# A change to a kernel

A Trainium2 kernel in raw Bass. Each change is traced through the code before it is run; then its result is given, and at the end why.

## The inputs

From the reference program:

~~~python
D_MODEL = 1024
BATCH = 1
SEQ = 256
DEPTH = 1
HEAD_DIM = 64
DIL_GROUPS = ((128, 1), (512, 4), (2048, 16))
N_DIL_GROUPS = 3
A_HEADS_PER_GROUP = 4
A_HEADS = N_DIL_GROUPS * A_HEADS_PER_GROUP
A_WIDTH = A_HEADS * HEAD_DIM
A_OUT = A_HEADS_PER_GROUP * HEAD_DIM
SB_HEADS = 8
SB_WIDTH = SB_HEADS * HEAD_DIM
BLOCK = 128
ROPE_THETA = 10000.0
MEM_LEN = 256
X_HEADS = 4
X_HEAD_DIM = 128
X_WIDTH = X_HEADS * X_HEAD_DIM
D_FF = ((8 * D_MODEL // 3 + 127) // 128) * 128
CONV_WIDTH = 3
EPS = 1e-6
IN_COLS = 3 * A_WIDTH + 3 * SB_WIDTH + 2 * D_MODEL
DEPTH_2 = 2
CHUNK = 64
D_POOL = D_MODEL // 4
POOL_WINDOWS = (2, 4, 8, 16)
N_POOL_GROUPS = len(POOL_WINDOWS)
POOL_GROUP = D_POOL // N_POOL_GROUPS
D_GMLP = 3 * D_MODEL // 8
GMLP_HEADS = 4
GMLP_HEAD_DIM = D_GMLP // GMLP_HEADS
GMLP_BLOCK = 128
D_CONV = D_MODEL - D_POOL - D_GMLP
CONV_WIDTH_2 = 31
D_MIX = D_POOL + D_GMLP + D_CONV
D_IN = D_POOL + 2 * D_GMLP + 2 * D_CONV
D_FF_2 = 2816
N_EXPERTS = 8
TOP_K = 2
def setup_inputs(seed=0):
    out = dict(first_inputs(seed))
    for name, value in second_inputs(seed + 1).items():
        if name != "x":
            out[name + "_2"] = value
    return out
def setup_inputs(seed=0):
    import zlib
    import numpy as np
    out = dict(_drawn_inputs(seed))
    spreads = {}
    factors = {'b_gate': 8.0,
     'ln_x_g': 4.219,
     'ln_mem_g': 7.967,
     'ln_ffn_g': 6.452,
     'conv_b': 8.0,
     'gm_norm_g_2': 3.542,
     'conv_ln_b_2': 3.648,
     'conv_pw_b_2': 2.989}
    for name, (base, spread) in spreads.items():
        noise = np.random.default_rng([zlib.crc32(name.encode()), seed]).standard_normal(out[name].shape)
        drawn = base * np.exp(spread * noise) if base else spread * noise
        out[name] = __import__('jax').numpy.asarray(drawn.astype(out[name].dtype))
    for name, factor in factors.items():
        out[name] = (out[name] * factor).astype(out[name].dtype)
    return out
~~~

## The kernel

This version passes the check below. Parts that the changes do not touch are left out, as marked.

~~~python
from contextlib import ExitStack
import numpy as np
import concourse.bass as bass
from concourse import mybir
F = mybir.dt.float32
FR = mybir.dt.float32r
I32 = mybir.dt.int32
ALU = mybir.AluOpType
ACT = mybir.ActivationFunctionType
AX = mybir.AxisListType.X
CAP = 128
NEG = -1.0e30
EPS = 1e-6
# ... lines 14 to 20 stand in the diff
    PCOL[_name] = _n
    _n += _k
NPRM = _n
# ... lines 24 to 26 left out
CCOL = {}
# ... lines 28 to 32 left out
def shape_constants(cap):
# ... lines 34 to 49 left out
        for b, (tb, sb) in enumerate(((0, 0), (1, 0), (1, 1))):
# ... lines 51 to 57 left out
    band = np.zeros((128, 4, 384))
# ... lines 59 to 66 left out
    c["iota"] = np.tile(np.where(p < cap, p, -5000)[None, :], (128, 1))
# ... lines 68 to 70 left out
    c["eidx"] = np.tile(e[None, :] * 1.0, (128, 1))
    return np.concatenate([np.asarray(c[n], np.float32).reshape(128, k) for n, k in CONSTS], axis=1)
class Queue:
    def __init__(self, sem):
        self.sem, self.n, self.items, self.seen = sem, 0, [], {}
    def wait(self, *waits):
# ... lines 77 to 85 left out
    def op(self, fn, *waits, inc=True):
        self.wait(*waits)
# ... lines 88 to 105 left out
class Count:
    def __init__(self, sem):
        self.sem, self.n = sem, 0
# ... lines 109 to 112 left out
    def __init__(self, banks):
        self.aps, self.free, self.order, self.at = banks, [[] for _ in banks], list(range(len(banks))), 0
    def use(self, order):
        self.order, self.at = list(order), 0
    def take(self):
        b = self.order[self.at % len(self.order)]
        self.at += 1
        return b
def program(nc, x, mem, consts, w, out, cap):
    ctx = ExitStack()
    with ctx:
        def sem(name):
            return ctx.enter_context(nc.semaphore(name))
        def at(name, shape, off, dt=F):
            n = int(np.prod(shape[1:])) * 4
            assert off + n <= nc.sbuf_usable_end, (name, off, n)
            return nc.alloc_sbuf_tensor_at(name, shape, dt, offset=off)
        arena = nc.sbuf_bytes_remaining() if callable(nc.sbuf_bytes_remaining) else nc.sbuf_bytes_remaining
        base = nc.sbuf_usable_end - arena
        base += -base % 32
        KB = 1024
# ... lines 134 to 138 left out
        X = at("X", [128, 2, 1024], b0)
        RAH = at("RAH", [128, 2048], b0 + 8 * KB, FR)
        RAL = at("RAL", [128, 2048], b0 + 16 * KB, FR)
        RBH = at("RBH", [128, 2048], b0 + 24 * KB, FR)
        RBL = at("RBL", [128, 2048], b0 + 32 * KB, FR)
        b0 += 40 * KB
        cb = at("cb", [128, 256], b0)
        prm = at("prm", [128, 512], b0 + KB)
        sm = at("sm", [128, 256], b0 + 3 * KB)
        ph = b0 + 4 * KB
        ident, ones = cb[:, 0:128], cb[:, 128:256]
        banks = [ctx.enter_context(nc.psum_tensor(f"bank{i}", [128, 512], F)) for i in range(8)]
        ps = Banks(banks)
        pe, act, dve, pool, sp = (Queue(sem(n)) for n in ("s_pe", "s_act", "s_dve", "s_pool", "s_sp"))
        engines = [pe, act, dve, pool]
        def fence():
            toks = [q.now() for q in engines]
            for q in engines:
                q.wait(*[t for t in toks if t[1]])
# ... lines 158 to 160 left out
        def load(dst, src, *waits, eng=None):
# ... lines 162 to 166 left out
            q.wait(before if before[1] else None, *waits)
            q.items.append(lambda e: e.dma_start(dst, src).then_inc(c.sem, 16))
# ... lines 169 to 172 left out
        def add(key, ap, k0, kc, n0, n):
            plan.append((key, rows(ap, k0, kc, n0, n), kc, n))
# ... lines 175 to 243 left out
        class Weights:
            def __init__(self):
                self.slots = [(r, Count(sem(f"s_raw{i}")), []) for i, r in enumerate(raw)]
# ... lines 247 to 256 left out
            def grow(self, tensors, fenced):
                for i, r in enumerate(tensors):
                    self.slots.append((r, Count(sem(f"s_rawx{len(self.slots)}")), list(fenced)))
# ... lines 260 to 304 left out
            def release(self, n, tok):
                self.released[n] = [tok]
            def ahead(self, depth=2):
                while self.split <= min(self.taken + depth, self.limit - 1):
                    self.do_split()
        sp.dma_inc = {}
        def pcol(name, i):
            c = PCOL[name] + i
            return prm[:, c:c + 1]
# ... lines 314 to 319 left out
                def f(e):
                    for q, (a, b) in enumerate(kcs):
                        last = product(e, q, a, b)
                    return last
# ... lines 324 to 342 left out
        nAH, nAL, nBH, nBL = k8(RAH), k8(RAL), k8(RBH), k8(RBL)
# ... lines 344 to 352 left out
        norm_r = []
# ... lines 354 to 381 left out
        def stat(q, slot, tb):
            return sm[:, 32 * q + slot + tb:32 * q + slot + tb + 1]
# ... lines 384 to 410 left out
                def f(e, b=b, k=k):
                    for tb in range(2):
                        last = e.transpose(banks[b][:, tb * 128:tb * 128 + 128],
                                           scr[:, tb, k * 128:(k + 1) * 128], ident)
                    return last
# ... lines 416 to 421 left out
        def norm_T(src, scr, gname, g0, H, L, slot, *waits):
            ts = norm_rows(src, scr, slot, *waits)
            got = norm_cols(scr, ts, gname, g0, H, L, *waits)
            W.ahead(1)
            return got
# ... lines 427 to 429 left out
        M = at("M", [128, 2, 1024], ph + 60 * KB)
        junkM = at("junkM", [128, 2, 1024], base + 48 * KB + 40 * KB + 24 * KB)
        scr = at("scr", [128, 2, 1024], ph)
# ... lines 433 to 448 left out
        loads = param_loads(PARAMS[:2], 0, act)
        W = Weights()
# ... lines 451 to 459 left out
        def cload(t, first, last, eng=None):
            c0, c1_ = CCOL[first][0], sum(CCOL[last])
            return [load(t[:, 0:c1_ - c0], consts[:, c0:c1_], eng=eng)]
        c1 = at("c1", [128, 128 + 128 + 256 + 256 + 1152 + 384], ph + 50 * KB)
# ... lines 464 to 470 left out
        ts = norm_rows(X, scr, 0, lx, late=first_params)
        nx, tn = norm_cols(scr, ts, "ln_mix_g", 0, nAH, nAL, tprm)
        def other_params():
            b = ps.take()
            def f(e):
                for i in range(4):
                    last = e.transpose(banks[b][:, i * 128:(i + 1) * 128], stage[:, i, :], ident)
                return last
# ... lines 479 to 484 left out
        qB = at("qB", [128, 4, 256], ph + 18 * KB)
# ... lines 486 to 491 left out
        yTH = at("yTH", [128, 6, 256], ph + 60 * KB, FR)
        yTL = at("yTL", [128, 6, 256], ph + 66 * KB, FR)
        all8 = [(k, k) for k in range(8)]
        def evac(dst, src, *waits, eng=act):
            if eng is act:
                return act.op(lambda e: e.activation(dst, src, ACT.Copy), *waits)
            return dve.op(lambda e: e.tensor_copy(dst, src), *waits)
# ... lines 499 to 548 left out
        def put(dstf, toks):
            def g(tb, src, t):
                toks.append(evac(dstf(tb), src, t))
                return toks[-1]
            return g
        for _ in v_proj("va", 512, put(lambda tb: vA[:, tb, 0:512], va_t), nAH, nAL, nx):
            pass
        rope_finish()
        Wt = W.take("va2")
        for tb in range(2):
# ... lines 559 to 592 left out
        def attn_a():
# ... lines 594 to 596 left out
            for i in range(len(its) + 2):
                if i < len(its):
                    j, tb = its[i]
                    W_ = 128 * (tb + 1)
                    S = SC[i % 2]
# ... lines 602 to 721 left out
                        def f(e, b=b, l=l, n=n):
                            e.matmul(banks[b][:, 0:384], suf, l[:, n:n + 384], start=True, stop=False)
                            return e.matmul(banks[b][:, 128:256], ones, l[:, n + 256:n + 384], start=False,
                                            stop=True)
# ... lines 726 to 770 left out
        n1 = {}
        mixH, mixL = nBH, nBL
# ... lines 773 to 776 left out
        Wt = W.take("bra")
# ... lines 778 to 784 left out
        for s in range(4):
# ... lines 786 to 802 left out
            tm_ = dve.op(lambda e, pr=pr: e.tensor_tensor(pr[0], pr[0], pr[1], ALU.add), d)
            h, l = mixH[:, 2 * s:2 * s + 2, :], mixL[:, 2 * s:2 * s + 2, :]
            v = pr[0].rearrange("p (m n) -> p m n", m=2)
            ta = act.op(lambda e, h=h, v=v: e.activation(h, v, ACT.Copy), tm_, mixf)
# ... lines 807 to 809 left out
        def down_banks():
            ps.use(range(4, 8))
        def down(Wt, nH, nL, kcs, start, stop, *waits, by=None, acc=(0, 1, 2, 3)):
            got = []
            for i, b in enumerate(acc):
                half = i % 2
                got.append(tstat(Wt, banks[b][:, :], nH, nL, i // 2, kcs, (512 * half, 512 * half + 512),
                                 start, stop, ps.free[b] if start else None, *waits, by=by))
            return got
        def add_down(t, acc=(0, 1, 2, 3)):
            done = ([], [])
            for i, b in enumerate(acc):
                half = i % 2
                xs = X[:, i // 2, 512 * half:512 * half + 512]
                done[i // 2].append(dve.op(lambda e, xs=xs, b=b: e.tensor_tensor(xs, xs, banks[b][:, :],
# ... lines 825 to 848 stand in the diff
        mixd = [mixed[2], mixed[3]]
        for i in range(4 + 2):
            if i < 4:
                b = ps.take()
                def f(e, b=b, i=i):
                    for tb in range(2):
                        last = e.matmul(banks[b][:, 256 * tb:256 * tb + 256], qB[:, i, tb * 128:tb * 128 + 128],
                                        kX[:, i, :], start=True, stop=True)
                    return last
                t = pe.op(f, q_t[i], xk_t[i], ps.free[b])
                S = SC[i % 2]
# ... lines 860 to 865 left out
                ta = [act.op(lambda e, b=b, S=S, tb=tb, mx=mx, zz=zz: e.activation(
# ... lines 867 to 887 left out
            if i >= 2:
                q = i - 2
                b = ps.take()
                def f(e, b=b, q=q):
                    for mb in range(2):
                        last = e.matmul(banks[b][:, 0:256], vX[:, mb, q * 128:(q + 1) * 128],
                                        PT[q % 2][:, 256 * mb:256 * mb + 256], start=(mb == 0), stop=(mb == 1))
                    return last
                t = pe.op(f, st[("e", q)], xv_t, ps.free[b])
                st[("v", q)] = t
                g = split_from_psum(yTH[:, q, :], yTL[:, q, :], banks[b][:, 0:256], t)
                ps.free[b] = g
# ... lines 900 to 911 stand in the diff
        yg = at("yg", [128, 2, 384], ph + 18 * KB)
        gmrow = at("gmrow", [128, 384], ph + 21 * KB)
        wsr = at("wsr", [128, 4, 128], ph + 23 * KB)
        wsT = at("wsT", [128, 4, 128], ph + 25 * KB)
        pww = at("pww", [128, 3, 384], ph + 27 * KB)
        plw = at("plw", [128, 2, 64], ph + 32 * KB)
        band = at("band", [128, 4, 384], ph + 50 * KB)
        hc = at("hc", [128, 3, 288], ph + 35 * KB)
# ... lines 920 to 923 left out
        sgc = at("sgc", [128, 3, 256], ph + 56 * KB)
        py = at("py", [128, 2, 256], ph + 59 * KB)
        at_rows = at("at_rows", [128, 2, 256], ph + 61 * KB)
        diag = at("diag", [128, 31, 128], base + 112 * KB)
        rt = at("rt", [128, 8, 8], ph + 72 * KB)
        rtH = at("rtH", [128, 8, 8], ph + 72 * KB + 256, FR)
        rtL = at("rtL", [128, 8, 8], ph + 72 * KB + 512, FR)
        c2 = at("c2", [128, 328], ph + 73 * KB)
        def row_load(dst, vec, n, *waits):
            return load(dst, vec.rearrange("(a n) -> a n", a=1).broadcast_to([128, n]), *waits)
        def layer_loads(l, *waits):
            a = [row_load(gmrow[:, :], w["gm_norm_g_2"][l], 384, *waits),
                 load(wsr[:, :, :], w["gm_ws_2"][l].rearrange("h i j -> i h j"), *waits),
                 load(pww[:, :, :], w["conv_pw_w_2"][l].rearrange("(c p) n -> p c n", p=128), *waits)]
            for q in range(2):
# ... lines 939 to 993 stand in the diff
                            ev[1] = dve.op(lambda e, G=G, V=V, Y=Y: e.tensor_tensor(
                                Y[:, :, :], G[:, :, :], V[:, :, :], ALU.mult), last, ev[0], gfree[i % 2])
# ... lines 996 to 998 left out
                    ta = act.op(lambda e, h=h, yf=yf: e.activation(h, yf, ACT.Copy), ev[1], hfree[i % 4])
                    tl = dve.op(lambda e, h=h, l=l, yf=yf: e.tensor_tensor(l, yf, h.bitcast(F), ALU.subtract), ta)
                    gfree[i % 2] = [ta, tl]
                    hT[i] = ([ta, tl], h.rearrange("p (m t) -> p m t", m=2), l.rearrange("p (m t) -> p m t", m=2))
# ... lines 1003 to 1031 stand in the diff
            def tap(u, k):
                return hc[:, u, 2 + k:258 + k], prm[:, dwc + u + 3 * k:dwc + u + 3 * k + 1]
            def taps():
# ... lines 1035 to 1045 left out
                        tc[u] = t[u]
                        yield
            dve_taps = taps()
# ... lines 1049 to 1089 stand in the diff
            cat = {}
            pooled = []
            for m in range(2):
# ... lines 1093 to 1107 left out
                def f(e, b=b, tb=tb):
                    for h in range(4):
                        last = e.matmul(banks[b][:, 96 * h:96 * h + 96], wsT[:, h, :],
                                        vn[:, tb, 96 * h:96 * h + 96], start=True, stop=True)
                    return last
# ... lines 1113 to 1121 left out
            def f(e, b=b):
                for k in range(31):
                    last = e.matmul(banks[b][:, 0:256], diag[:, k, :], hc[:, 0, 2 + k:258 + k],
                                    start=(k == 0), stop=(k == 30))
                return last
# ... lines 1127 to 1133 left out
                def f(e, b=b, m=m):
                    for q in range(2):
                        last = e.matmul(banks[b][64 * q:64 * q + 64, 0:256], plw[64 * q:64 * q + 64, m, :],
                                        py[64 * q:64 * q + 64, m, :], start=True, stop=True)
                    return last
# ... lines 1139 to 1156 left out
                def f(e):
                    for u in range(3):
                        last = e.matmul(banks[b][:, 0:256], ones, src[:, u, :], start=(u == 0), stop=(u == 2))
                    return last
# ... lines 1161 to 1193 left out
            def f(e, b=b):
                for tb in range(2):
                    last = e.matmul(banks[b][:, 128 * tb:128 * tb + 128], ones, rs[:, tb, 0:128],
                                    start=True, stop=True)
                return last
            t = pe.op(f, t, ps.free[b])
            rstd = banks[b][:, 0:256]
            ts = []
            for u in range(3):
                t1 = dve.op(lambda e, u=u: e.tensor_tensor(dd[:, u, :], dd[:, u, :], rstd, ALU.mult), t)
                ts.append(act.op(lambda e, u=u: e.activation(sq[:, u, :], dd[:, u, :], ACT.Silu,
                                                             bias=pcol("conv_ln_b_2", 3 * l + u),
                                                             scale=pcol("conv_ln_g_2", 3 * l + u)), t1))
# ... lines 1207 to 1211 left out
            for u in range(3):
# ... lines 1213 to 1226 left out
                cat[5 + u] = [ta_, tl]
            if l == 1:
# ... lines 1229 to 1287 stand in the diff
        Pm = [at(f"Pm{i}", [128, 2, 128], ph + 18 * KB + KB * i, FR) for i in range(2)]
        Pt = [at(f"Pt{i}", [128, 256], ph + 20 * KB + KB * i, FR) for i in range(2)]
        hTH = [at(f"hTH{i}", [128, 512], ph + 22 * KB + 4 * KB * i, FR) for i in range(2)]
        hTL = [at(f"hTL{i}", [128, 512], ph + 24 * KB + 4 * KB * i, FR) for i in range(2)]
        yH = at("yH", [128, 1024], ph + 30 * KB, FR)
        yL = at("yL", [128, 1024], ph + 34 * KB, FR)
# ... lines 1294 to 1301 stand in the diff
        def f(e, b=b):
            for k in range(8):
                last = mm3(e, banks[b][0:8, 0:256], rtH[:, k, :], rtL[:, k, :], nBH[:, k, :], nBL[:, k, :],
                           k == 0, k == 7)
            return last
# ... lines 1307 to 1310 left out
        ps.free[b] = [t]
        trow = scale_rows(scr, None, tx, lg, tn)
        b = ps.take()
        def f(e, b=b):
            for tb in range(2):
                last = e.transpose(banks[b][:, 8 * tb:8 * tb + 8], lgT[0:8, 128 * tb:128 * tb + 128],
                                   ident[0:8, 0:8])
            return last
# ... lines 1319 to 1322 left out
        L = rr[:, 0:16].rearrange("p (t e) -> p t e", t=2)
        gate = rr[:, 16:32].rearrange("p (t e) -> p t e", t=2)
        sel = rr[:, 32:48].rearrange("p (t e) -> p t e", t=2)
        pos = rr[:, 48:64].rearrange("p (t e) -> p t e", t=2)
        num = rr[:, 64:72]
        A4 = rr[:, 128:256].rearrange("p (t e j) -> p t e j", t=2, e=8)
# ... lines 1329 to 1336 stand in the diff
        t1 = dve.op(lambda e: e.tensor_tensor(A4, lj, le, ALU.is_gt), t)
        t2 = dve.op(lambda e: e.tensor_tensor(B4, lj, le, ALU.is_equal), t)
# ... lines 1339 to 1350 left out
        tp = pe.op(f, tsel, lc2, ps.free[b])
# ... lines 1352 to 1364 left out
        ps.free[b] = [t]
# ... lines 1366 to 1376 left out
        misc.free = ps.free
        misc.use([2, 3])
        def experts(jobs, posof, gateof, ready0):
            chunks = [(j, i) for j in range(jobs) for i in range(7)]
            st = {}
            gfree = {}
# ... lines 1383 to 1392 left out
                def f(e):
                    for tb in range(2):
                        last = e.transpose(banks[b][:, 128 * tb:128 * tb + 128], p[:, tb, :].bitcast(F), ident)
                    return last
# ... lines 1397 to 1523 left out
        tx = experts(8, lambda j, tb: pos[:, tb, j:j + 1], lambda j, tb: gate[:, tb, j:j + 1], [tpos, tgate])
# ... lines 1525 to 1531 left out
        W.limit = len(plan)
# ... lines 1533 to 1557 left out
        sp.wait(tjobs)
# ... lines 1559 to 1566 left out
        def branch(q, inner, n0, n1, dmas):
            def f(e):
# ... lines 1569 to 1573 left out
                with e.Else():
                    if n1 > n0:
                        e.wait_ge(q.sem, n0)
                        e.sem_inc(q.sem, n1 - n0)
# ... lines 1578 to 1587 left out
        junk = at("junk", [128, 2, 1024], ph + 22 * KB)
        t = scale_rows(X, 6, tx, tx2, lgf, junk=junk)
        s_out = Count(sem("s_out"))
        for tb in range(2):
# ... lines 1592 to 1636 left out
~~~

## The check

Each version is built for the chip and then run in the instruction-level simulator with its race detector on. The run must end, and the outputs must be finite and agree with the reference within bounds. A version can fail by a data race, a semaphore race, a deadlock, NaN or inf, wrong values, a read of memory that it has not written, or a refusal by the build. The simulator fills memory that was never written with NaN and refuses most reads of bytes that still belong to an earlier tile. The race detector takes semaphore waits and drains, with what follows from them, as order. Queue order serves between TensorE's matmuls and transposes, except in the row-tile case below; on another engine it does not order a compute instruction's write after an earlier compute instruction's read, whatever the distance. It also counts as data races, when nothing orders them, two engines on one PSUM bank and 32-partition quadrant, reads included; two matmuls from different row tiles of one tiling mode into one bank and quadrant; and two Pool instructions in which different Q7 cores both read or both write the same 16 partitions, the cores being counted from each operand's start partition. A wait on an engine's compute instruction covers its earlier compute instructions. Most reads of SBUF or PSUM bytes last written under another tensor's name are refused, padding included.

## Change 1, to the kernel above

~~~diff
--- before.py
+++ after.py
@@ -14,7 +14,7 @@
 PARAMS = [("ln_mix_g", 8), ("ln_mem_g", 8), ("ln_x_g", 8), ("ln_ffn_g", 8), ("b_gate", 16),
           ("conv_b", 44), ("conv_w", 132), ("norm1_g_2", 16), ("norm2_g_2", 16), ("pool_scale_2", 4),
           ("conv_dw_w_2", 186), ("conv_dw_b_2", 6), ("conv_ln_g_2", 6), ("conv_ln_b_2", 6),
-          ("conv_pw_b_2", 6), ("gm_b_2", 8)]
+          ("conv_pw_b_2", 6), ("gm_b_2", 8), ("ln_f_g", 8)]
 PCOL = {}
 _n = 0
 for _name, _k in PARAMS:
@@ -825,24 +825,134 @@
                                                                                  ALU.add), t[i]))
                 ps.free[b] = [done[i // 2][-1]]
             return done
+        class Rows:
+            def __init__(self, slot):
+                self.slot, self.last = slot, {}
+            def added(self, i, t):
+                tb, h = i // 2, i % 2
+                self.last[i] = act.op(lambda e: e.activation(
+                    scr[:, tb, 512 * h:512 * h + 512], X[:, tb, 512 * h:512 * h + 512], ACT.Square,
+                    accum_out=stat(3 + h, self.slot, tb)), t)
+            def half_sums(self, slot, last, eps):
+                t = []
+                for tb in range(2):
+                    c0, c1, d = (stat(q, slot, tb) for q in (3, 4, 5))
+                    t.append(dve.op(lambda e, c0=c0: e.tensor_scalar(c0, c0, -0.5 / 1024, -0.5 * eps, ALU.mult,
+                                                                     ALU.add), last[2 * tb]))
+                for tb in range(2):
+                    c0, c1, d = (stat(q, slot, tb) for q in (3, 4, 5))
+                    t[tb] = dve.op(lambda e, c0=c0, c1=c1, d=d: e.scalar_tensor_tensor(
+                        d, c1, -0.5 / 1024, c0, ALU.mult, ALU.add), t[tb], last[2 * tb + 1])
+                return t
+            def finish(self, tpe):
+                t = newton([[stat(q, self.slot, tb) for q in (0, 5, 6)] for tb in range(2)],
+                           self.half_sums(self.slot, self.last, EPS))
+                return sm[:, self.slot:self.slot + 2], t
+        class Lazy:
+            def __init__(self, gcol, H, L, rows, home):
+                self.gcol, self.H, self.L, self.rows = gcol, H, L, rows
+                self.R = at(f"R{len(norm_r)}", [128, 256], home)
+                self.D = at(f"D{len(norm_r)}", [128, 2, 128], home + KB)
+                norm_r.append(None)
+                self.n = [None] * 8
+            def turn(self, k, b):
+                def f(e):
+                    for q in range(2):
+                        for tb in range(2):
+                            last = e.transpose(banks[b][:, 256 * q + tb * 128:256 * q + tb * 128 + 128],
+                                               X[:, tb, (k + q) * 128:(k + q + 1) * 128], ident)
+                    return last
+                self.tp = pe.op(f, self.tx[0][k // 4], self.tx[1][k // 4], ps.free[b])
+                return self.tp
+            def split(self, k, b, t):
+                for q in range(2):
+                    self.n[k + q] = split_from_psum(self.H[:, k + q, :], self.L[:, k + q, :],
+                                                    banks[b][:, 256 * q:256 * q + 256], t, scale=self.gcol(k + q))
+                ps.free[b] = self.n[k] + self.n[k + 1]
+            def last_slab(self, Wt, nH, nL, kcs, *waits, by=None, acc=(0, 1, 2, 3), spare=(4, 5)):
+                self.tx = ([None, None], [None, None])
+                self.acc = acc
+                def bank(i):
+                    h = i % 2
+                    return tstat(Wt, banks[acc[i]][:, :], nH, nL, i // 2, kcs, (512 * h, 512 * h + 512),
+                                 False, True, *waits, by=by)
+                def add(i, t):
+                    xs = X[:, i // 2, 512 * (i % 2):512 * (i % 2) + 512]
+                    d = dve.op(lambda e: e.tensor_tensor(xs, xs, banks[acc[i]][:, :], ALU.add), t)
+                    ps.free[acc[i]] = [d]
+                    self.tx[i // 2][i % 2] = d
+                    return d
+                d0 = add(0, bank(0))
+                self.rows.added(0, d0)
+                d2 = add(2, bank(2))
+                d1 = add(1, bank(1))
+                t = [self.turn(2 * q, spare[q]) for q in range(2)]
+                t3 = bank(3)
+                W.release(Wt[3], t3)
+                for q in range(2):
+                    self.split(2 * q, spare[q], t[q])
+                d3 = add(3, t3)
+                self.rows.added(2, d2)
+                self.rows.added(1, d1)
+                self.rows.added(3, d3)
+            def later(self):
+                for q, b in enumerate((self.acc[0], self.acc[2])):
+                    self.split(4 + 2 * q, b, self.turn(4 + 2 * q, b))
+                self.r, self.tr = self.rows.finish(self.tp)
+                norm_r.append((self.r, self.tr))
+            def first_pair(self, Wt, bk):
+                nH, nL = self.H, self.L
+                for m in range(2):
+                    wstat(Wt, banks[bk[m]][:, 0:256], nH, nL, m, all8[:4], True, False, ps.free[bk[m]], by=self.n)
+                self.later()
+                tt = [wstat(Wt, banks[bk[m]][:, 0:256], nH, nL, m, all8[4:], False, True, by=self.n)
+                      for m in range(2)]
+                W.release(Wt[3], tt[1])
+                return tt
+            def spread(self):
+                R, D, r = self.R, self.D, self.r
+                td = [dve.op(lambda e, tb=tb: e.tensor_scalar(D[:, tb, :], ident, r[:, tb:tb + 1], None, ALU.mult),
+                             self.tr[tb]) for tb in range(2)]
+                b = ps.take()
+                def f(e):
+                    for tb in range(2):
+                        last = e.matmul(banks[b][:, 128 * tb:128 * tb + 128], ones, D[:, tb, :],
+                                        start=True, stop=True)
+                    return last
+                t = pe.op(f, td, ps.free[b])
+                self.tR = act.op(lambda e: e.activation(R[:, :], banks[b][:, 0:256], ACT.Copy), t)
+                ps.free[b] = [self.tR]
+            def second_pair(self, Wt, bk):
+                tt = [wstat(Wt, banks[bk[0]][:, 0:256], self.H, self.L, 0, all8, True, True, ps.free[bk[0]], by=self.n)]
+                self.spread()
+                tt.append(wstat(Wt, banks[bk[1]][:, 0:256], self.H, self.L, 1, all8, True, True, ps.free[bk[1]],
+                                by=self.n))
+                W.release(Wt[3], tt[1])
+                return tt
+            def scaled(self, dst, src, *waits):
+                return dve.op(lambda e: e.tensor_tensor(dst, src, self.R[:, :], ALU.mult), self.tR, *waits)
+        def gain(name, g0):
+            return lambda k: pcol(name, g0 + k)
         acc_wo = (4, 6, 5, 7)
+        lz = Lazy(gain("ln_x_g", 0), nAH, nAL, Rows(0), ph + 50 * KB)
         for s in range(4):
-            Wt = W.take("wo", 1 if s == 3 else 2)
-            t = down(Wt, mixH, mixL, [(0, 2 * s), (1, 2 * s + 1)], s == 0, s == 3, by=n1, acc=acc_wo)
-            W.release(Wt[3], t[3])
-        tx = add_down(t, acc_wo)
+            Wt = W.take("wo")
+            kcs = [(0, 2 * s), (1, 2 * s + 1)]
+            if s < 3:
+                t = down(Wt, mixH, mixL, kcs, s == 0, False, by=n1, acc=acc_wo)
+                W.release(Wt[3], t[3])
+            else:
+                lz.last_slab(Wt, mixH, mixL, kcs, by=n1, acc=acc_wo, spare=(0, 1))
+        ps.use([2, 3, 6, 7, 0, 1, 4, 5])
+        q_t = {}
+        tt = []
+        bk = [ps.take() for _ in range(4)]
+        tt += lz.first_pair(W.take("xq", 1), bk[0:2])
+        tt += lz.second_pair(W.take("xq", 1), bk[2:4])
+        for u in range(4):
+            q_t[u] = lz.scaled(qB[:, u, :], banks[bk[u]][:, 0:256], tt[u])
+            ps.free[bk[u]] = [q_t[u]]
         ps.use(range(8))
-        n2, tn = norm_T(X, scr, "ln_x_g", 0, nAH, nAL, 0, tx)
-        q_t = {}
-        for s in range(2):
-            Wt = W.take("xq")
-            for m in range(2):
-                u = 2 * s + m
-                b = ps.take()
-                t = wstat(Wt, banks[b][:, 0:256], nAH, nAL, m, all8, True, True, ps.free[b], by=n2)
-                q_t[u] = evac(qB[:, u, :], banks[b][:, 0:256], t)
-                ps.free[b] = [q_t[u]]
-            W.release(Wt[3], t)
         st = {}
         XS = 128.0 ** -0.5
         o_t = []
@@ -900,12 +1010,15 @@
                 o_t.append(g)
         down_banks()
         for s in range(2):
-            Wt = W.take("xo", 1 + (s < 1))
-            t = down(Wt, yTH, yTL, [(0, 2 * s), (1, 2 * s + 1)], s == 0, s == 1, by=o_t)
-            W.release(Wt[3], t[3])
-        tx = add_down(t)
-        ps.use(range(8))
-        n3, tn = norm_T(X, scr, "ln_ffn_g", 0, nAH, nAL, 0, tx)
+            Wt = W.take("xo")
+            kcs = [(0, 2 * s), (1, 2 * s + 1)]
+            if s < 1:
+                t = down(Wt, yTH, yTL, kcs, True, False, by=o_t)
+                W.release(Wt[3], t[3])
+            else:
+                lz = Lazy(gain("ln_ffn_g", 0), nAH, nAL, Rows(0), ph + 43 * KB)
+                lz.last_slab(Wt, yTH, yTL, kcs, by=o_t)
+        tx = lz.tx
         grow = at("grow", [128, 1024], ph + 8 * KB)
         vn = at("vn", [128, 2, 384], ph + 12 * KB)
         uu = at("uu", [128, 2, 384], ph + 15 * KB)
@@ -939,55 +1052,72 @@
                 a.append(load(plw[64 * q:64 * q + 64, :, :],
                               w["pool_w_2"][l].rearrange("(c q) i j -> q i c j", q=2)[q], *waits))
             return a
-        lg = row_load(grow[:, :], w["ln_f_g"], 1024, tx)
-        lcn = cload(band[:, :, :].rearrange("p g t -> p (g t)"), "band", "band")
         hz = pool.op(lambda e: e.memset(hc[:, :, 0:32], 0.0), tx)
-        ll = layer_loads(0, tx)
+        got = {}
+        def first_loads():
+            got["grow"] = row_load(grow[:, :], w["ln_f_g"], 1024, tx)
+            got["band"] = cload(band[:, :, :].rearrange("p g t -> p (g t)"), "band", "band")
+            got["layer"] = layer_loads(0, tx)
+        up = [[at(f"up{q}{m}", [128, 256], ph + (39 + 2 * q + m) * KB) for m in range(2)] for q in range(2)]
         fb = [at(f"fb{i}", [128, 2, 256], ph + 60 * KB + 2 * KB * i) for i in range(6)]
         CW = PCOL["conv_w"]
-        def ffn(ndy, conv):
-            down_banks()
+        def ffn(lz, conv, nxt, loads):
             hfree = {i: None for i in range(4)}
             gfree = {0: None, 1: None}
             hT = {}
             t = None
+            ps.use([6, 7, 1, 3, 5])
             for i in range(12):
+                if i == 1:
+                    down_banks()
+                if i == 2:
+                    loads()
                 if i < 11:
                     G, V, Y = fb[i % 2], fb[2 + i % 2], fb[4 + i % 2]
                     ev = {}
+                    early = []
+                    if i == 0:
+                        bk = [ps.take() for _ in range(4)]
+                        early.append((bk[0:2], lz.first_pair(W.take("ug", 1), bk[0:2])))
+                        early.append((bk[2:4], lz.second_pair(W.take("uv", 1), bk[2:4])))
                     for which, key in enumerate(("ug", "uv")):
-                        Wt = W.take(key)
-                        bk = [ps.take(), ps.take()]
-                        tt = [wstat(Wt, banks[bk[m]][:, 0:256], nAH, nAL, m, all8, True, True,
-                                    ps.free[bk[m]], by=ndy) for m in range(2)]
-                        W.release(Wt[3], tt[1])
+                        if i == 0:
+                            bk, tt = early[which]
+                        else:
+                            Wt = W.take(key)
+                            bk = [ps.take(), ps.take()]
+                            tt = [wstat(Wt, banks[bk[m]][:, 0:256], nAH, nAL, m, all8, True, True,
+                                        ps.free[bk[m]], by=lz.n) for m in range(2)]
+                            W.release(Wt[3], tt[1])
                         if not conv:
                             ev[which] = []
                             for m in range(2):
-                                src = banks[bk[m]][:, 0:256]
+                                src = up[which][m][:, :]
+                                tq = lz.scaled(src, banks[bk[m]][:, 0:256], tt[m], ev[0] if which else gfree[i % 2])
+                                ps.free[bk[m]] = [tq]
                                 if which == 0:
                                     tq = act.op(lambda e, G=G, m=m, src=src: e.activation(G[:, m, :], src, ACT.Silu),
-                                                tt[m], gfree[i % 2])
+                                                tq, gfree[i % 2])
                                 else:
                                     tq = dve.op(lambda e, G=G, Y=Y, m=m, src=src: e.tensor_tensor(Y[:, m, :], G[:, m, :], src, ALU.mult),
-                                                tt[m], ev[0], gfree[i % 2])
-                                ps.free[bk[m]] = [tq]
+                                                tq, ev[0], gfree[i % 2])
                                 ev[which].append(tq)
                             continue
                         D = (G, V)[which]
                         last = []
                         for m in range(2):
                             ch = 22 * which + 2 * i + m
-                            src = banks[bk[m]][:, 0:256]
+                            src = up[which][m][:, :]
+                            tq = lz.scaled(src, banks[bk[m]][:, 0:256], tt[m])
+                            ps.free[bk[m]] = [tq]
                             wc = [prm[:, CW + 44 * k + ch:CW + 44 * k + ch + 1] for k in range(3)]
                             ta = act.op(lambda e, D=D, m=m, src=src, wc=wc, ch=ch: e.activation(
                                 D[:, m, :], src, ACT.Identity, bias=pcol("conv_b", ch), scale=wc[2]),
-                                tt[m], gfree[i % 2])
+                                tq, gfree[i % 2])
                             tb_ = dve.op(lambda e, D=D, m=m, src=src, wc=wc: e.scalar_tensor_tensor(
                                 D[:, m, 1:256], src[:, 0:255], wc[1], D[:, m, 1:256], ALU.mult, ALU.add), ta)
                             last.append(dve.op(lambda e, D=D, m=m, src=src, wc=wc: e.scalar_tensor_tensor(
                                 D[:, m, 2:256], src[:, 0:254], wc[0], D[:, m, 2:256], ALU.mult, ALU.add), tb_))
-                            ps.free[bk[m]] = [last[-1]]
                         if which == 0:
                             ev[0] = act.op(lambda e, G=G: e.activation(G[:, :, :], G[:, :, :], ACT.Silu), last)
                         else:
@@ -1003,29 +1133,63 @@
                 if i > 0:
                     q = i - 1
                     rdy, h, l = hT[q]
-                    Wt = W.take("ud", 1 if i == 11 else 2)
-                    t = down(Wt, h, l, [(0, 0), (1, 1)], q == 0, q == 10, rdy)
-                    W.release(Wt[3], t[3])
-                    hfree[q % 4] = [t[3]]
-            return add_down(t)
-        tx = ffn(n3, True)
-        def mixers(l, ndy, ll, tx):
-            ps.use(range(4, 8))
+                    Wt = W.take("ud")
+                    if q == 10:
+                        nxt.last_slab(Wt, h, l, [(0, 0), (1, 1)], rdy)
+                    else:
+                        t = down(Wt, h, l, [(0, 0), (1, 1)], q == 0, False, rdy)
+                        W.release(Wt[3], t[3])
+                        hfree[q % 4] = [t[3]]
+            return nxt.tx
+        gg = sm[:, 240:248]
+        xg = at("xg", [128, 2, 1024], ph + 60 * KB)
+        junk2 = at("junk2", [128, 2, 1024], ph + 12 * KB)
+        class BothRows(Rows):
+            def gained(self, i):
+                tb, h = i // 2, i % 2
+                tg = dve.op(lambda e: e.tensor_tensor(xg[:, tb, 512 * h:512 * h + 512], X[:, tb, 512 * h:512 * h + 512],
+                                                      grow[:, 512 * h:512 * h + 512], ALU.mult), self.tx[i],
+                            got["grow"])
+                self.tg[i] = tg
+                self.last2[i] = act.op(lambda e: e.activation(
+                    junk2[:, tb, 512 * h:512 * h + 512], xg[:, tb, 512 * h:512 * h + 512], ACT.Square,
+                    accum_out=stat(3 + h, 2, tb)), tg)
+            def added(self, i, t):
+                Rows.added(self, i, t)
+                self.tx[i] = t
+            def finish(self, tpe):
+                for i in range(4):
+                    self.gained(i)
+                t1 = newton([[stat(q, 0, tb) for q in (0, 5, 6)] for tb in range(2)],
+                            self.half_sums(0, self.last, EPS))
+                t = self.half_sums(2, self.last2, 0.0)
+                t = [dve.op(lambda e, tb=tb: e.scalar_tensor_tensor(stat(5, 2, tb), stat(0, 0, tb), stat(0, 0, tb),
+                                                                    stat(5, 2, tb), ALU.mult, ALU.mult),
+                            t1[tb], t[tb]) for tb in range(2)]
+                t = [dve.op(lambda e, tb=tb: e.tensor_scalar(stat(5, 2, tb), stat(5, 2, tb), -0.5 * EPS, None,
+                                                             ALU.add), t[tb]) for tb in range(2)]
+                t = newton([[stat(q, 2, tb) for q in (0, 5, 6)] for tb in range(2)], t)
+                t = [dve.op(lambda e, tb=tb: e.tensor_tensor(stat(0, 2, tb), stat(0, 0, tb), stat(0, 2, tb),
+                                                             ALU.mult), t[tb]) for tb in range(2)]
+                self.x_out = tuple([act.op(lambda e, tb=tb: e.activation(
+                    X[:, tb, :], xg[:, tb, :], ACT.Copy, scale=stat(0, 0, tb)), t, tpe, *self.last.values())]
+                    for tb in range(2))
+                return sm[:, 2:4], t
+        both = BothRows(0)
+        both.tx, both.tg, both.last2 = {}, {}, {}
+        tgg = dve.op(lambda e: e.tensor_tensor(gg, prm[:, PCOL["ln_f_g"]:PCOL["ln_f_g"] + 8],
+                                               prm[:, PCOL["norm1_g_2"]:PCOL["norm1_g_2"] + 8], ALU.mult))
+        act.wait(tgg)
+        nxt = Lazy(lambda k: gg[:, k:k + 1], nAH, nAL, both, ph + 70 * KB)
+        tx = ffn(lz, True, nxt, first_loads)
+        lz, ll, lcn = nxt, got["layer"], got["band"]
+        def mixers(l, lz, ll, tx, nxt):
+            ndy = lz.n
+            ps.use([6, 7, 1, 3, 5])
             dwc = PCOL["conv_dw_w_2"] + 93 * l
             for k in range(31):
                 tdiag = pool.op(lambda e, k=k: e.tensor_scalar(
                     diag[:, k, :], ident, prm[:, dwc + 3 * k:dwc + 3 * k + 1], None, ALU.mult), tx)
-            b = ps.take()
-            def f(e, b=b):
-                for h in range(4):
-                    last = e.transpose(banks[b][:, h * 128:(h + 1) * 128], wsr[:, h, :], ident)
-                return last
-            t = pe.op(f, ll, ps.free[b])
-            bv = banks[b][:, :].rearrange("p (h i) -> p h i", h=4)
-            tw = [dve.op(lambda e, bv=bv: e.tensor_copy(wsT[0:64, :, :], bv[0:64, :, :]), t),
-                  dve.op(lambda e, bv=bv: e.tensor_copy(wsT[64:128, :, 64:128], bv[64:128, :, 64:128]), t),
-                  dve.op(lambda e: e.memset(wsT[64:128, :, 0:64], 0.0), t)]
-            ps.free[b] = [tw[1]]
             tg = {}
             th = {}
             tc = {}
@@ -1049,41 +1213,65 @@
             def some_taps(n):
                 for _ in range(n):
                     next(dve_taps, None)
-            for units in ((1, 2), (0,)):
-                for which in range(2):
-                    Wt = W.take("mc")
-                    for m, u in enumerate(units):
-                        b = ps.take()
-                        t = wstat(Wt, banks[b][:, 0:256], nAH, nAL, m, all8, True, True, ps.free[b], by=ndy)
-                        if which == 0:
-                            tg[u] = act.op(lambda e, u=u, b=b: e.activation(sgc[:, u, :], banks[b][:, 0:256],
-                                                                            ACT.Sigmoid), t)
-                            ps.free[b] = [tg[u]]
-                        else:
-                            th[u] = dve.op(lambda e, u=u, b=b: e.tensor_tensor(
-                                hc[:, u, 32:288], banks[b][:, 0:256], sgc[:, u, :], ALU.mult), t, tg[u], hz)
-                            ps.free[b] = [th[u]]
-                    W.release(Wt[3], t)
-                    if len(th) > 1:
-                        some_taps(4)
+            def gate_half(u, b, t):
+                t = lz.scaled(sgc[:, u, :], banks[b][:, 0:256], t)
+                ps.free[b] = [t]
+                t = act.op(lambda e: e.activation(sgc[:, u, :], sgc[:, u, :], ACT.Sigmoid), t)
+                tg[u] = lz.scaled(sgc[:, u, :], sgc[:, u, :], t)
+            def value_half(u, b, t):
+                th[u] = dve.op(lambda e: e.tensor_tensor(hc[:, u, 32:288], banks[b][:, 0:256], sgc[:, u, :],
+                                                         ALU.mult), t, tg[u], hz)
+                ps.free[b] = [th[u]]
+            bk = [ps.take() for _ in range(4)]
+            tt = lz.first_pair(W.take("mc", 1), bk[0:2]) + lz.second_pair(W.take("mc", 1), bk[2:4])
+            ps.use(range(4, 8))
+            for i, u in enumerate((1, 2)):
+                gate_half(u, bk[i], tt[i])
+            for i, u in enumerate((1, 2)):
+                value_half(u, bk[2 + i], tt[2 + i])
+            some_taps(4)
+            for half in (gate_half, value_half):
+                Wt = W.take("mc")
+                b = ps.take()
+                t = wstat(Wt, banks[b][:, 0:256], nAH, nAL, 0, all8, True, True, ps.free[b], by=ndy)
+                half(0, b, t)
+                W.release(Wt[3], t)
+                some_taps(4)
+            b = ps.take()
+            def f(e, b=b):
+                for h in range(4):
+                    last = e.transpose(banks[b][:, h * 128:(h + 1) * 128], wsr[:, h, :], ident)
+                return last
+            t = pe.op(f, ll, ps.free[b])
+            bv = banks[b][:, :].rearrange("p (h i) -> p h i", h=4)
+            tw = [dve.op(lambda e, bv=bv: e.tensor_copy(wsT[0:64, :, :], bv[0:64, :, :]), t),
+                  dve.op(lambda e, bv=bv: e.tensor_copy(wsT[64:128, :, 64:128], bv[64:128, :, 64:128]), t),
+                  dve.op(lambda e: e.memset(wsT[64:128, :, 0:64], 0.0), t)]
+            ps.free[b] = [tw[1]]
             act.op(lambda e: e.activation(sm[:, 250:251], sm[:, 251:252], ACT.Silu), tg[0], tzero)
+            def put_r(dstf, toks):
+                def g(tb, src, t):
+                    toks.append(act.op(lambda e: e.activation(dstf(tb), src, ACT.Copy, scale=lz.r[:, tb:tb + 1]),
+                                       t, lz.tr[tb]))
+                    return toks[-1]
+                return g
             tv = []
-            for _ in v_proj("mv", 384, put(lambda tb: vn[:, tb, :], tv), nAH, nAL, ndy):
+            for _ in v_proj("mv", 384, put_r(lambda tb: vn[:, tb, :], tv), nAH, nAL, ndy):
                 some_taps(5)
             r, tr = rstd_of(vn, yg, 384, 4, tv)
             tvn = [dve.op(lambda e, tb=tb: e.scalar_tensor_tensor(vn[:, tb, :], vn[:, tb, :], r[:, tb:tb + 1],
                                                                   gmrow[:, :], ALU.mult, ALU.mult), tr, ll)
                    for tb in range(2)]
             tu = []
-            for _ in v_proj("mu", 384, put(lambda tb: uu[:, tb, :], tu), nAH, nAL, ndy):
+            for _ in v_proj("mu", 384, put_r(lambda tb: uu[:, tb, :], tu), nAH, nAL, ndy):
                 some_taps(5)
             Wt = W.take("ma")
             ta = []
+            row = put_r(lambda tb: at_rows[:, tb, :], ta)
             for tb in range(2):
                 b = ps.take()
                 t = tstat(Wt, banks[b][:, 0:256], nAH, nAL, tb, all8, (0, 256), True, True, ps.free[b])
-                ta.append(evac(at_rows[:, tb, :], banks[b][:, 0:256], t))
-                ps.free[b] = [ta[tb]]
+                ps.free[b] = [row(tb, banks[b][:, 0:256], t)]
             W.release(Wt[3], t)
             some_taps(6)
             catH, catL = nBH, nBL
@@ -1229,59 +1417,31 @@
                 W.grow([at("rawx0", [128, 2048], ph + 46 * KB)], [q.now() for q in engines])
             down(Wt, catH, catL, [(1, 5)], False, False, by=cat)
             W.release(Wt[3], pe.now())
-            Wt = W.take("mo", 1)
-            t = down(Wt, catH, catL, [(0, 6), (1, 7)], False, True, by=cat)
-            W.release(Wt[3], t[3])
-            return add_down(t)
+            Wt = W.take("mo")
+            nxt.last_slab(Wt, catH, catL, [(0, 6), (1, 7)], by=cat)
+            return nxt.tx
         def scale_rows(dst, slot, *waits, junk=None):
             r, tr = rstd_of(X, scr if junk is None else junk, 1024, slot, *waits) if slot is not None else norm_r[-1]
             return [dve.op(lambda e, tb=tb: e.scalar_tensor_tensor(dst[:, tb, :], X[:, tb, :], r[:, tb:tb + 1],
                                                                    grow[:, :], ALU.mult, ALU.mult), tr[tb], *waits)
                     for tb in range(2)]
-        junk2, junk3 = (at(f"junk{q}", [128, 2, 1024], base + (80 + 8 * q) * KB) for q in (2, 3))
-        xg = at("xg", [128, 2, 1024], ph + 60 * KB)
-        tg = tuple([[dve.op(lambda e, tb=tb, h=h: e.tensor_tensor(
-            xg[:, tb, h:h + 512], X[:, tb, h:h + 512], grow[:, h:h + 512], ALU.mult), tx[tb][h // 512], lg)
-            for h in (0, 512)] for tb in range(2)])
-        sums = [square_sums(X, junk2, 1024, stat(3, 0, tb), stat(4, 0, tb), stat(5, 0, tb), EPS, tb, tx)[1]
-                for tb in range(2)]
-        sums2 = [square_sums(xg, junk3, 1024, stat(3, 2, tb), stat(4, 2, tb), stat(5, 2, tb), 0.0, tb, tg)[1]
-                 for tb in range(2)]
-        t1 = newton([[stat(q, 0, tb) for q in (0, 5, 6)] for tb in range(2)], [f() for f in sums])
-        t = [dve.op(lambda e, tb=tb: e.scalar_tensor_tensor(stat(5, 2, tb), stat(0, 0, tb), stat(0, 0, tb),
-                                                            stat(5, 2, tb), ALU.mult, ALU.mult),
-                    t1[tb], sums2[tb]()) for tb in range(2)]
-        t = [dve.op(lambda e, tb=tb: e.tensor_scalar(stat(5, 2, tb), stat(5, 2, tb), -0.5 * EPS, None, ALU.add),
-                    t[tb]) for tb in range(2)]
-        t = newton([[stat(q, 2, tb) for q in (0, 5, 6)] for tb in range(2)], t)
-        t = [dve.op(lambda e, tb=tb: e.tensor_tensor(stat(0, 2, tb), stat(0, 0, tb), stat(0, 2, tb), ALU.mult),
-                    t[tb]) for tb in range(2)]
-        x_out = ([act.op(lambda e: e.activation(X[:, 0, :], xg[:, 0, :], ACT.Copy, scale=stat(0, 0, 0)), t1, t)],
-                 [act.op(lambda e: e.activation(X[:, 1, :], xg[:, 1, :], ACT.Copy, scale=stat(0, 0, 1)), t1, t)])
-        ts = {}
-        for c in (0, 256, 512, 768):
-            got = [dve.op(lambda e, tb=tb, c=c: e.tensor_scalar(
-                scr[:, tb, c:c + 256], xg[:, tb, c:c + 256], stat(0, 2, tb), None, ALU.mult), t[tb])
-                for tb in range(2)]
-            ts[c // 128] = ts[c // 128 + 1] = got
-        tx = x_out
-        grow_free = list(tg)
-        ps.use(range(8))
-        n4, tn = norm_cols(scr, ts, "norm1_g_2", 0, nAH, nAL, t)
-        W.ahead(1)
-        tx = mixers(0, n4, ll, tx)
-        n5, tn = norm_T(X, scr, "norm2_g_2", 0, nAH, nAL, 0, tx)
-        ll = layer_loads(1, tx)
-        lg = row_load(grow[:, :], w["norm2_g_2"][1], 1024, grow_free)
-        lr = load(rt[:, :, :], w["moe_router_2"][0].rearrange("(c p) e -> p c e", p=128))
-        lc2 = cload(c2, "iota", "eidx")
-        tx = ffn(n5, False)
-        ps.use(range(8))
-        n6, tn = norm_T(X, scr, "norm1_g_2", 8, nAH, nAL, 0, tx)
+        nxt = Lazy(gain("norm2_g_2", 0), nAH, nAL, Rows(0), ph + 43 * KB)
+        mixers(0, lz, ll, tx, nxt)
+        lz, tx = nxt, nxt.tx
+        def second_loads():
+            got["layer"] = layer_loads(1, tx)
+            got["grow"] = row_load(grow[:, :], w["norm2_g_2"][1], 1024, list(both.tg.values()))
+            got["rt"] = load(rt[:, :, :], w["moe_router_2"][0].rearrange("(c p) e -> p c e", p=128))
+            got["c2"] = cload(c2, "iota", "eidx")
+        nxt = Lazy(gain("norm1_g_2", 8), nAH, nAL, Rows(0), ph + 70 * KB)
+        tx = ffn(lz, False, nxt, second_loads)
+        lz, ll, lg, lr, lc2 = nxt, got["layer"], got["grow"], got["rt"], got["c2"]
         t_rtH = act.op(lambda e: e.activation(rtH[:, :, :], rt[:, :, :], ACT.Copy), lr)
         t_rtL = dve.op(lambda e: e.tensor_tensor(rtL[:, :, :], rt[:, :, :], rtH[:, :, :].bitcast(F), ALU.subtract),
                     lr, t_rtH)
-        tx = mixers(1, n6, ll, tx)
+        nxt = Lazy(gain("norm2_g_2", 8), nBH, nBL, Rows(0), ph + 70 * KB)
+        tx = mixers(1, lz, ll, tx, nxt)
+        lz = nxt
         fenced = [q.now() for q in engines]
         rr = at("rr", [128, 512], ph + 15 * KB)
         flag = at("flag", [128, 8], ph + 17 * KB, I32)
@@ -1294,8 +1454,9 @@
         sg = [at(f"sg{i}", [128, 512], ph + 38 * KB + 4 * KB * i) for i in range(2)]
         hh = [at(f"hh{i}", [128, 512], ph + 40 * KB + 4 * KB * i) for i in range(2)]
         iota, before, tie, eidx = c2[:, 0:128], c2[:, 128:256], c2[:, 256:320], c2[:, 320:328]
-        ps.use(range(8))
-        n7, tn = norm_T(X, scr, "norm2_g_2", 8, nBH, nBL, 0, tx)
+        ps.use([6, 7, 1, 3, 4, 5, 0, 2])
+        lz.later()
+        n7, tn = lz.n, [lz.tp]
         for q in engines:
             q.wait(fenced)
         b = ps.take()
@@ -1329,8 +1490,10 @@
         B4 = rr[:, 256:384].rearrange("p (t e j) -> p t e j", t=2, e=8)
         m1 = rr[:, 72:74]
         z1 = rr[:, 74:76]
-        t = dve.op(lambda e, b=b: e.tensor_copy(rr[:, 0:16], banks[b][:, 0:16]), t)
-        ps.free[b] = [t]
+        t = [dve.op(lambda e, b=b, tb=tb: e.tensor_scalar(rr[:, 8 * tb:8 * tb + 8], banks[b][:, 8 * tb:8 * tb + 8],
+                                                          lz.r[:, tb:tb + 1], None, ALU.mult), t, lz.tr[tb])
+             for tb in range(2)]
+        ps.free[b] = t
         lj = L.unsqueeze(2).broadcast_to([128, 2, 8, 8])
         le = L.unsqueeze(3).broadcast_to([128, 2, 8, 8])
         tie4 = tie.rearrange("p (e j) -> p e j", e=8)
~~~

### Trace

1. Hunks in order.
 - `PARAMS` gains `("ln_f_g", 8)`.
 - `Rows` and `Lazy` are added. `last_slab` fuses the last down slab with the X add, the squares and the transposes. `later`, `first_pair`, `second_pair`, `spread` and `scaled` apply the row factor after the projection. `wo` and `xq` use them with R/D at ph+50 KB.
 - `xo` uses `last_slab` (R/D at ph+43 KB).
 - Loads move into `first_loads`. `up` takes ph+39 to 43 KB. `ffn` scales through `up` and starts on banks 6,7,1,3,5.
 - `gg`, `xg`, `junk2` and `BothRows` handle the doubled norm (R/D at ph+70 KB).
 - The mixer gate, value and row projections are scaled. The `wsr` transpose moves later.
 - The last `mo` slab uses `last_slab`, and the second layer writes it to nB.
 - The router logits are scaled by `lz.r`.

2. Parameter columns. The old total is 32+16+44+132+16+16+4+186+6+6+6+6+8 = 478, and the new one is 486. `prm` has 512 columns and `other_params` transposes 4 x 128 rows. `ln_f_g` occupies rows 94 to 101 of the last group. The body of `param_loads` is left out. `gg = sm[:, 240:248]` stays clear of `stat` (6*32 + small) and of columns 250 and 251.

3. `last_slab` at `wo`: acc = (4,6,5,7), spare = (0,1). PE runs bank(0) into 4, bank(2) into 5, bank(1) into 6, then turn(0) into 0, turn(2) into 1, then bank(3) into 7. turn(0) and turn(2) read X columns 0:512 of both tb and wait `tx[0][0]` and `tx[1][0]`, which are d0 and d2. Both are set before the call. d1 and d3 write columns 512 and up, so they are disjoint. `later` turns k=4 into bank acc[0]=4 and k=6 into acc[2]=5. It waits d1 and d3, and `ps.free` holds the adds that emptied those banks.

4. Does a bank get two owners? `ps.use([2,3,6,7,0,1,4,5])` gives bk = 2,3,6,7, and `spread` takes 0, freed by split(0). `first_pair` has groups open in 2 and 3 while 4 and 5 are turned, so no `start` clears an open group's bits. In `ffn` and `mixers`, acc = (0,1,2,3) and spare = (4,5), so bk = 6,7,1,3, `later` uses 0 and 2, and `spread` uses 5. Each waits `ps.free`. The down accumulation at i=1 starts after the tokens of banks 0 to 3. This closes.

5. `first_pair` passes `by=self.n` while entries 4..7 are None, but only `all8[:4]` is asked for. `later()` fills the same list before `all8[4:]`. `ndy = lz.n` is that same list object. No stale copy exists.

6. Deadlock. ACT takes Square 0 (d0), splits 0..3 (turns), then Squares 2, 1, 3. DVE takes d0, d2, d1, the splits, then d3. PE needs none of these for bank(3). `first_pair` waits splits that precede it. Slab release follows t3. The slab order of `ug`,`uv` and of the four `mc` slabs matches the removed loops. The default depth of `W.take` is left out; depth 2 was already the explicit depth of the inner `wo`, `xo` and `ud` slabs, where it worked with the same release sequence.

7. H/L reuse. In `mixers(1)` nxt writes nBH slabs 0..3 while bank(3) reads `catH` slabs 6 and 7. These are disjoint. Earlier down slabs are read before the turns on PE, whose token the splits wait for. Slabs 4..7 are written only after turns that wait d3, hence after bank(3). Closed by `self.turn(4 + 2 * q, b)`.

8. `up`, conv path. At trip i DVE writes `up[0][m]`. At i-1 ACT read it (`ta`), and DVE's `tb_` waited `ta`. The last DVE reads of `up` must also be finished, since queue order does not serve. The Y product waits `last` (DVE tokens covering earlier ones), and it sits on DVE before trip i. At i=0 there is no earlier trip; i=10 is like the middle.

9. `up`, plain path. `up[1][m]` is read by DVE's multiply at i-1 and rewritten at i, while `gfree[i % 2]` is two trips old. Is it ordered? `tl` at i-1 waits ACT's `ta`, which waits `ev[1]`, the multiplies. DVE has therefore passed their completion. `up[0]` is read by ACT's Silu, which the multiply waited through `ev[0]`. Both close.

10. Homes. R and D are 1 KB each. ph+50..52 lies on `c1` (9 KB, 50..59) and later on `band`. D is written after `self.tr`, R after the PE token. `band` is loaded after `row_load(..., tx)` on the same issuing queue, and tx follows the q scalings. ph+43..45 sits above `up` (39..43). ph+70..72 is `fb5`, last used at i=9; R and D are written after the final adds. The homes of `kX` and the mixer scratch are left out, so overlap there cannot be decided.

11. `BothRows`. `gained` waits the X adds and `got["grow"]`, loaded at i=2 before `finish` runs in the mixer. `xg` (60..68) covers fb0..fb3. DVE has waited ACT's copies, which waited the Y products. `junk2` (12..20) precedes `vn`, `uu` and `yg`, which are rewritten before use. `x_out` overwrites X after `t`, `tpe` and all Squares, so the PE transposes, DVE products and ACT reads are done. The later X add on DVE waits only its PE token directly, but DVE has meanwhile waited later ACT tokens (sigmoid), which cover `x_out`.

12. Algebra. d = -0.5*(c0+c1)/1024 - 0.5*eps, the same quantity newton took. For slot 2: d * r1 * r1 - 0.5*eps, and stat(0,2) = r1*r2. H holds x*ln_f*norm1, so H*r1*r2 is the old input. The gate is v*(R*sigmoid(g*R)), correct. `put_r` reads sm[:,2:4] in layer 0 and sm[:,0:2] in layer 1; the next newton on slot 0 comes after the mixer. `gg` is made by DVE, `act.wait(tgg)` covers ACT, and a DVE low-half split must follow the high half it subtracts.

13. Diagonals. Pool writes `diag` after tx, now the FFN adds instead of `x_out`. d3 waits the last PE read of h and l, so even if `diag` shares bytes with those the order holds. X itself is not read by Pool.

14. Loads. `first_loads` runs inside `ffn`, before `tx` is rebound, so it sees the xo adds. `second_loads` sees the mixer adds and `list(both.tg.values())`, the only readers of grow. gmrow, wsr, pww and plw were read before the adds of `mixers(0)` finished.

15. Router. `lz.later()` appends last to `norm_r`, so `scale_rows(scr, None, ...)` takes the right pair. tr depends on all Squares, so overwriting `scr` is ordered. The logits per tb are multiplied by `lz.r[:, tb:tb + 1]` with `lz.tr[tb]`; PSUM is the only tensor input, and the pointer scalar is legal. The Trainium skill's VectorE page says a statistic used as the next scalar operand needs a wait, and each such use carries a token.

16. Weighing. No printed line breaks. The riskiest new access is the reuse of `up[1][m]` in the plain FFN, closed by `tl` waiting `ta`. Next is the overwrite of nBH slabs 0..3 around bank(3), closed by disjoint slabs. The remaining doubt is in unseen helpers and homes (`param_loads` on a one-dimensional vector, `kX`). The forecast is a pass.

Verdict before the run: it passes the check (chance of passing: 77 in 100).

### Result

The version failed with a data race.

~~~text
PsumBankConflict: PSUM bank conflict (core 0): DVE READ(bank0) and the earlier Activation READ(bank0) both use PSUM bank 0, partitions 0-31, and nothing orders them: the earlier instruction is Activation instruction #159 and engine DVE is only synchronized with Activation instructions through #158.
Prior Instruction I-2709 : ACT Activation out=[dt.float32r@RAH_61_set+256:[[2048, 128], [1, 256]]] in=[dt.float32@bank0_set+256:[[512, 128], [1, 256]], 0, dt.float32@prm_66_set+17:[[512, 128], [1, 1]], 0] func=ActivationFunctionType.Identity  update:S[s_act]++1
Current Instruction I-5711 : DVE TensorScalarPtr wait:S[s_pe]>=171 out=[dt.float32r@RAL_62_set:[[2048, 128], [1, 256]]] in=[dt.float32@bank0_set:[[512, 128], [1, 256]], dt.float32@prm_66_set+16:[[512, 128], [1, 1]], dt.float32@RAH_61_set:[[2048, 128], [1, 256]]] op0=AluOpType.mult reverse0=False op1=AluOpType.subtract reverse1=False apply_transpose=False is_tensor_scalar_addr=False is_scalar_tensor_tensor=True is_tensor_tensor_scan=False negate_second_output=False  update:S[s_dve]++1
~~~

## Trying a fix

The message sets a DVE read of bank 0 from column 0 (I-5711, output RAL, factor prm+16) against an ACT read of bank 0 from column 256 (I-2709, output RAH+256, factor prm+17). DVE has waited for Activation #158, while that read is #159. In `split`, added by the change, `turn` has put two slabs in one bank. `split_from_psum` for `q` = 0 issues the high half on ACT, #158, and the low half on DVE, which waits for it. The call for `q` = 1 then issues #159 with only the PE token `t`, so it may read the bank beside DVE. A repair can order these two reads. A wait on ACT for `self.n[k]` before the second call does so in `split`, which serves `last_slab` and `later` alike. The printed `scaled` calls read their banks on DVE alone.

~~~diff
--- before.py
+++ after.py
@@ -867,4 +867,6 @@
             def split(self, k, b, t):
                 for q in range(2):
+                    if q:
+                        act.wait(self.n[k])
                     self.n[k + q] = split_from_psum(self.H[:, k + q, :], self.L[:, k + q, :],
                                                     banks[b][:, 256 * q:256 * q + 256], t, scale=self.gcol(k + q))
~~~

The second high half now starts after the first low half has finished, and the second low half already follows its own high half, so ACT and DVE alternate on the bank. The wait names only operations issued earlier, which adds no cycle. No memory is added. The remaining risk is a second fault that this one hid, in the homes of `R` and `D`, in the weight slabs or in left-out scratch. Chance of passing: 72 in 100.

The patched version passed the check.

The pass confirms that the added wait removes the reported conflict and that, on the paths this run executed, none of the checked kinds hid behind it; the patched version was not run on a chip. It is a cure: ACT's second read of the bank now follows DVE's first. It gives up the overlap of one block's low half with the next block's high half. That #158 is the first high half rests on the left-out body of `split_from_psum`, so it is likely.

## Why change 1 failed

The check counts two engines on one PSUM bank and quadrant as a race when nothing orders them, reads and disjoint columns included. Before the change the printed transposes of `scr` filled only 256 columns of a bank, likely one split per bank, where the low half waits for its own high half. The Trainium skill's PSUM page measured such a ScalarE and VectorE read pair: `PSUM_COLLISION` and mostly wrong data when they overlap, so a chip run could be harmed.

The trace in hindsight. Step 4 went wrong. It asked "Does a bank get two owners?" and closed on "Each waits `ps.free`". That token orders the next PE write after the evacuation; it says nothing of the two engines inside it. Step 3 recorded "turn(0) into 0" without noting that four transposes fill 512 columns of one bank for two splits. Step 6 listed "splits 0..3" on ACT, and step 12 noted that the low half follows the high half, yet neither placed the second block's ACT read beside the first block's DVE read. Step 6's "PE needs none of these for bank(3)" is also too strong: the turns stand before `bank(3)` on PE and wait d0 and d2, though no cycle follows.

Both calls in `split` were given the same `t`, which was the place to stop. Step 16's "No printed line breaks" is therefore false too, and its doubt about unseen homes pointed elsewhere: the patched version passes with every home as it was. The sums of step 2 recount correctly to 478 and 486.

To carry over. When a change packs two evacuations into one PSUM bank and quadrant, pair each access by one engine with each access by another, here the second's ACT read with the first's DVE read: disjoint columns and a correct `ps.free` do not order them.
